# A change to a kernel

A Trainium2 kernel in Tile. Each change is traced through the code before it is run; then its result is given, and at the end why.

## The inputs

From the reference program:

~~~python
D_MODEL = 1024
BATCH = 1
SEQ = 512
DEPTH = 2
N_HEADS = 16
HEAD_DIM = D_MODEL // N_HEADS
D_FF = -(-8 * D_MODEL // (3 * 256)) * 256
N_A_LAYERS = DEPTH // 2
N_B_LAYERS = DEPTH - N_A_LAYERS
BLOCK = 128
ROPE_THETA = 10000.0
NORM_EPS = 1e-6
DILATED_BRANCHES = ((128, 1), (512, 4), (2048, 16))
N_A_LAYERS_2 = DEPTH // 2
N_B_LAYERS_2 = DEPTH - N_A_LAYERS_2
HG_HEADS = 8
HG_DIM = D_MODEL // HG_HEADS
HG_CHUNK = 32
SW_Q_HEADS = 16
SW_KV_HEADS = 4
SW_HEAD_DIM = D_MODEL // SW_Q_HEADS
SW_GROUP = SW_Q_HEADS // SW_KV_HEADS
SW_WINDOW = 128
REL_BUCKETS = 32
REL_MAX_DIST = 128
FFN_DIM = 2816
CONV_WIDTH = 3
ALPHA = (2.0 * DEPTH) ** 0.25
BETA = (8.0 * DEPTH) ** -0.25
LN_EPS = 1e-5
RMS_EPS = 1e-6
_drawn_inputs = setup_inputs
def setup_inputs(seed=0):
    out = dict(first_inputs(seed))
    for name, value in second_inputs(seed + 1).items():
        if name != "x":
            out[name + "_2"] = value
    return out
def setup_inputs(seed=0):
    import zlib
    import numpy as np
    out = dict(_drawn_inputs(seed))
    spreads = {}
    factors = {'norm_mix': 3.402,
     'norm_kv': 8.0,
     'norm_ffn': 3.038,
     'norm_final': 2.821,
     'hgrn_lb_logits_2': 4.947,
     'hgrn_gnorm_w_2': 29.438,
     'swa_sinks_2': 31.274,
     'rel_bias_2': 4.545,
     'ffn_conv_b_2': 8.0}
    for name, (base, spread) in spreads.items():
        noise = np.random.default_rng([zlib.crc32(name.encode()), seed]).standard_normal(out[name].shape)
        drawn = base * np.exp(spread * noise) if base else spread * noise
        out[name] = __import__('jax').numpy.asarray(drawn.astype(out[name].dtype))
    for name, factor in factors.items():
        out[name] = (out[name] * factor).astype(out[name].dtype)
    return out
~~~

## The kernel

This version passes the check below. Parts that the changes do not touch are left out, as marked.

~~~python
import math
from itertools import chain
import numpy as np
import concourse.bass as bass
from concourse import mybir
F32 = mybir.dt.float32
F32R = mybir.dt.float32r
I32 = mybir.dt.int32
U8 = mybir.dt.uint8
AF = mybir.ActivationFunctionType
ALU = mybir.AluOpType
PSUM = bass.MemoryType.PSUM
P = 128
S = 512
# ... lines 15 to 20 left out
LAG = 2
# ... lines 22 to 35 left out
def plan():
    out = []
    def cols(w, m, ks=range(KT), gain=None):
        out.append((w, [(k, m) for k in ks], gain))
# ... lines 40 to 62 left out
    for s in range(4):
        for c in (0, 1):
            cols("kv", 2 * s + c, gain="norm_kv")
            cols("q_b", 2 * s + c, gain="norm_mix1")
        rows("kv", 8 + 2 * s, gain="norm_kv")
# ... lines 68 to 102 left out
CONSTS = (("ident", 128), ("ntri", 128), ("causal", 128), ("cos", 512), ("sin", 512), ("lncount", 512),
# ... lines 104 to 110 left out
def _shape_constants():
# ... lines 112 to 116 left out
    put("ident", np.eye(P))
# ... lines 118 to 143 left out
def _lay_out(x, norm_mix, w_qkv_a, w_o_a, norm_kv, w_kv, w_q_b, w_o_b, norm_ffn, w_gate, w_up, w_down,
# ... lines 145 to 147 left out
    mats = {
        "qkv": w_qkv_a[0], "o_a": w_o_a[0], "kv": w_kv, "q_b": w_q_b[0], "o_b": w_o_b[0],
# ... lines 150 to 157 left out
    for i, (name, tiles, _) in enumerate(blocks):
# ... lines 159 to 180 left out
class Ring:
    def __init__(self, items):
        self.items, self.i = items, -1
    def next(self):
        self.i += 1
        return self.items[self.i % len(self.items)]
class Prog:
    def __init__(self, tc, A, out, stop=None):
        self.tc, self.nc, self.A, self.out, self.stop = tc, tc.nc, A, out, stop
    def defer(self, f):
        self.pend.append(f)
    def flush(self):
        pend, self.pend = self.pend, []
        for f in pend:
            f()
    def mm(self, out, l, r, start, stop=False):
        self.nc.tensor.matmul(out, lhsT=l, rhs=r, start=start, stop=True, skip_group_check=True)
    def warm(self, n):
        for _ in range(n):
            self.mm(self.bank[0][:, 0:P], self.ones, self.ones, True)
# ... lines 201 to 238 left out
    def w_lo(self, eng=None):
# ... lines 240 to 245 left out
        (eng or self.nc.vector).tensor_tensor(out=lo[:, 0:n], in0=st[:, 0:n], in1=hi[:, 0:n].bitcast(F32), op=ALU.subtract)
# ... lines 247 to 266 left out
    def mm3(self, out, lh, ll, rh, rl, start):
        self.mm(out, lh, rh, start)
        self.mm(out, ll, rh, False)
        self.mm(out, lh, rl, False)
    def cols(self, name, ks, rhs, bank, evac, grain=4, then=None):
        hi, lo = self.w_next(name)
        for t, k in enumerate(ks):
            c = slice(t * P, (t + 1) * P)
            self.mm3(bank, hi[:, c], lo[:, c], rhs[0][:, k, :], rhs[1][:, k, :], t == 0)
            if (t + 1) % grain == 0 and t + 1 < len(ks):
# ... lines 277 to 281 left out
    def cols_n(self, names, ks, rhs, banks, evacs, mid=None):
        wa = [self.w_next(n) for n in names]
        for t, k in enumerate(ks):
# ... lines 285 to 291 left out
    def first_cols(self, names, rhs, banks, evacs, scaled=None, ready=None, late=False):
# ... lines 293 to 309 left out
        self.flush()
        evacs[2](banks[2])
        self.flush()
    def rows(self, name, lhs, banks, evac, grain=16):
        wb = [self.w_next(name), self.w_next(name)]
        for i in range(4):
# ... lines 316 to 319 left out
            for k in range(KT):
# ... lines 321 to 323 left out
                self.mm(out, xh, hi[:, c], k == 0 and i % 2 == 0)
                self.mm(out, xl, hi[:, c], False)
                self.mm(out, xh, lo[:, c], False)
# ... lines 327 to 335 left out
    def half_unit(self, blk, rhs, bank, own=False):
# ... lines 337 to 342 left out
    def late_a(self, name, rhs, banks, evac, grain=4):
        for m in range(8):
            yield from self.cols(name, range(LATE), rhs, banks.next(), lambda b, m=m: evac(m, b), grain)
    def late_b(self, name, rhs, banks, evac, n=8 // LATE_M):
# ... lines 347 to 358 left out
        self.flush()
# ... lines 360 to 364 left out
    def late_end(self, name, rhs, g, b):
        run(self.late_b(name, rhs, Ring(self.bank[0:6]), self.ln_add, 1))
# ... lines 367 to 378 left out
    def weave(self, lin, n_lin, side, n_side, lead=0, first=0):
        done = 0
        for _ in range(lead):
            next(lin, None)
        for done in range(1, first + 1):
            next(side, None)
        for j in range(n_lin):
            next(lin, None)
# ... lines 387 to 389 left out
        run(lin)
        run(side)
    def pair_tiles(self, pool, o, p):
# ... lines 393 to 397 left out
        t = {n: [make(f"{n}{h}") for h in (0, 1)] for n in ("sk", "sq")}
        t["ql"] = make("ql")
        return t
    def pair_k(self, t, src, eng=None):
        nc = self.nc
        for h in (0, 1):
            own, oth = slice(64 * h, 64 * h + 64), slice(64 - 64 * h, 128 - 64 * h)
            nc.scalar.activation(out=t["sk"][h][own], in_=src[own], func=AF.Copy)
            self.defer(lambda h=h, own=own, oth=oth: (eng or nc.vector).tensor_tensor(
                out=t["sk"][h][oth], in0=src[own], in1=t["sk"][h][own].bitcast(F32), op=ALU.subtract))
    def pair_q(self, t, src, dup=None, eng=None):
        nc = self.nc
        for h in (0, 1):
            own, oth = slice(64 * h, 64 * h + 64), slice(64 - 64 * h, 128 - 64 * h)
            nc.scalar.activation(out=t["sq"][h][own], in_=src[own], func=AF.Copy)
            (dup or nc.vector).tensor_copy(out=t["sq"][h][oth], in_=src[own])
            self.defer(lambda h=h, own=own: (eng or nc.vector).tensor_tensor(
                out=t["ql"][own], in0=src[own], in1=t["sq"][h][own].bitcast(F32), op=ALU.subtract))
    def scores(self, out, t, h, lhs, ks, qs, start):
        own = slice(64 * h, 64 * h + 64)
        a = (t["sk"][h][:, ks], t["sq"][h][:, qs]), (t["sk"][h][own, ks], t["ql"][own, qs])
        for i, (k, q) in enumerate(a):
            self.mm(out, *((k, q) if lhs == "k" else (q, k)), start and i == 0)
    def split_act(self, dst, j, src, gain=None):
        nc = self.nc
        hi, lo = dst[0][:, j, :], dst[1][:, j, :]
        if gain is None:
            nc.scalar.activation(out=hi, in_=src, func=AF.Copy)
            self.defer(lambda: nc.vector.tensor_tensor(out=lo, in0=src, in1=hi.bitcast(F32), op=ALU.subtract))
        else:
            nc.scalar.activation(out=hi, in_=src, func=AF.Copy, scale=gain)
            self.defer(lambda: nc.vector.scalar_tensor_tensor(out=lo, in0=src, scalar=gain, in1=hi.bitcast(F32),
                                                              op0=ALU.mult, op1=ALU.subtract))
    def square_sum(self, m, src, eng):
        nc = self.nc
        if m == 0:
            nc.scalar.activation(out=self.acc, in_=src, func=AF.Square)
        else:
            sq = self.tmp.tile([P, S], F32, name="sq", bufs=3)
            nc.scalar.activation(out=sq, in_=src, func=AF.Square)
            self.defer(lambda: eng.tensor_tensor(out=self.acc, in0=self.acc, in1=sq, op=ALU.add))
# ... lines 439 to 453 left out
    def rms_stats(self):
        nc, bk, sm = self.nc, self.bank[7], self.small
        for i in range(4):
            self.mm(bk[:, 2 * i:2 * i + 2], self.acc[:, i * P:(i + 1) * P], self.ones[:, 0:2], i == 0)
        nc.vector.tensor_scalar(out=sm[:, 0:4], in0=bk[:, 0:8:2], scalar1=1.0 / 1024, scalar2=1e-6,
                                op0=ALU.mult, op1=ALU.add)
        run(self.rsqrt(self.r_tok, sm[:, 0:4], sm[:, 4:8]))
        for i in range(4):
            nc.vector.tensor_scalar(out=self.dg[:, i, :], in0=self.ident, scalar1=self.r_tok[:, i:i + 1], scalar2=None,
                                    op0=ALU.mult)
    def rms_bcast(self):
        bk = self.bank[7]
        for i in range(4):
            self.mm(bk[:, i * P:(i + 1) * P], self.ones, self.dg[:, i, :], i == 0)
        self.nc.scalar.activation(out=self.r_bc, in_=bk, func=AF.Copy)
    def ln_shift(self, m, banks):
        nc = self.nc
        if m == 1:
            bk = banks.next()
            self.mm(bk, self.mean_w, self.x[:, 0, :], True)
            nc.scalar.activation(out=self.r_bc, in_=bk, func=AF.Copy)
        for j in {0: (), 1: (0, 1)}.get(m, (m,)):
            nc.gpsimd.tensor_tensor(out=self.x[:, j, :], in0=self.x[:, j, :], in1=self.r_bc, op=ALU.subtract)
    def ln_add(self, m, bank, cs=slice(0, S), direct=False):
        nc, x, n = self.nc, self.x[:, m, cs], cs.stop - cs.start
        nc.vector.tensor_tensor(out=x, in0=x, in1=bank[:, 0:n], op=ALU.add)
        self.flush()
        if direct:
            sq = self.tmp.tile([P, S], F32, name="sq", bufs=3)[:, 0:n]
            nc.scalar.activation(out=sq, in_=x, func=AF.Square)
            self.direct = (x, sq)
# ... lines 485 to 489 left out
        else:
            nc.gpsimd.tensor_tensor(out=acc1, in0=acc1, in1=x, op=ALU.add)
            sq = self.tmp.tile([P, S], F32, name="sq", bufs=3)[:, 0:n]
            nc.scalar.activation(out=sq, in_=x, func=AF.Square)
            self.defer(lambda: nc.vector.tensor_tensor(out=acc, in0=acc, in1=sq, op=ALU.add))
    def ln_stats(self, hf):
        nc, ve, bk = self.nc, self.nc.vector, self.bank[7]
        for i in (0, 1):
            ts, td = slice((2 * hf + i) * P, (2 * hf + i + 1) * P), slice(i * P, (i + 1) * P)
            for c, acc in ((0, self.acc1), (2, self.acc)):
                self.mm(bk[:, 4 * i + c:4 * i + c + 2], acc[:, ts], self.avg, i + c == 0)
                if self.direct:
                    self.mm(bk[:, 4 * i + c:4 * i + c + 2], self.direct[c // 2][:, td], self.avg, False)
        mu, ms = bk[:, 0:8:4], bk[:, 2:8:4]
# ... lines 504 to 509 left out
        ve.scalar_tensor_tensor(out=v, in0=ms, scalar=1e-5, in1=t, op0=ALU.add, op1=ALU.subtract)
# ... lines 511 to 513 left out
        for i in (0, 1):
            ve.tensor_scalar(out=self.dg[:, 2 * hf + i, :], in0=self.ident, scalar1=r[:, i:i + 1], scalar2=None, op0=ALU.mult)
        yield
        for i in (0, 1):
            ve.tensor_scalar(out=self.dg2[:, 2 * hf + i, :], in0=self.ident, scalar1=m_[:, i:i + 1], scalar2=None, op0=ALU.mult)
        yield
    def ln_bcast(self, hf):
        bk = self.bank[6 + hf]
        for a, d in ((0, self.dg), (256, self.dg2)):
            for i in (0, 1):
                self.mm(bk[:, a + i * P:a + (i + 1) * P], self.ones, d[:, 2 * hf + i, :], a + i == 0)
        cs = slice(256 * hf, 256 * hf + 256)
        self.nc.scalar.activation(out=self.acc[:, cs], in_=bk[:, 0:256], func=AF.Copy)
        self.nc.scalar.activation(out=self.r_bc[:, cs], in_=bk[:, 256:512], func=AF.Copy)
    def ln_apply(self, hf):
# ... lines 529 to 531 left out
        def scale(m):
# ... lines 533 to 535 left out
            eng.tensor_tensor(out=t, in0=t, in1=self.r_bc[:, cs], op=ALU.subtract)
        def affine(m):
            t, x = ts.pop(m), self.x[:, m, cs]
            gm, bm = self.vec(g, m), self.vec(b, m)
            if split:
# ... lines 541 to 546 left out
                self.defer(lambda: nc.vector.tensor_tensor(out=lo, in0=x, in1=hi.bitcast(F32), op=ALU.subtract))
# ... lines 548 to 550 left out
        for m in range(KT + 1):
            if m < KT:
                scale(m)
            self.flush()
# ... lines 555 to 557 left out
        self.flush()
        yield
    def layer_norm(self, units, frees, g, b, split=True, table=None):
# ... lines 561 to 563 left out
        ring = Ring(self.bank[0:6])
        nu = len(units)
        for hf in (0, 1):
# ... lines 567 to 587 left out
            self.flush()
# ... lines 589 to 591 left out
    def bridge(self, units, third, done, fill=()):
# ... lines 593 to 611 left out
        for ks, us in ((range(1, 4), units[:2]), (range(4), units[2:]), (range(4, KT), units)):
            for k in ks:
# ... lines 614 to 648 left out
    def add_res(self, m, bank):
        self.nc.vector.tensor_tensor(out=self.x[:, m, :], in0=self.x[:, m, :], in1=bank, op=ALU.add)
        self.flush()
    def add_alpha(self, m, bank):
        self.nc.vector.scalar_tensor_tensor(out=self.x[:, m, :], in0=self.x[:, m, :], scalar=ALPHA, in1=bank,
                                            op0=ALU.mult, op1=ALU.add)
        self.flush()
    def setup(self):
# ... lines 657 to 664 left out
        self.bank = [self.ps.tile([P, S], F32, name=f"bank{i}") for i in range(8)]
        self.vecs = f.tile([P, NVEC], F32, name="vecs")
        self.ident = f.tile([P, P], F32, name="ident")
# ... lines 668 to 676 left out
        self.load_const(self.ident, "ident")
# ... lines 678 to 690 left out
    def setup2(self):
# ... lines 692 to 696 left out
        nc.vector.tensor_tensor(out=t[:, 8:16], in0=l0, in1=t[:, 0:8], op=ALU.subtract)
        nc.vector.tensor_tensor(out=t[:, 16:24], in0=l1, in1=t[:, 0:8], op=ALU.subtract)
# ... lines 699 to 717 left out
    def rel_rows(self, heads):
        nc = self.nc
        for h in heads:
            bk = self.bank[3 + h % 2]
            self.mm(bk[:, 0:384], self.rel[:, h:h + 1].to_broadcast([33, P]), self.hot, True)
            r = self.tmp.tile([P, S], F32, name="sq", bufs=3)[:, 0:384]
            nc.scalar.activation(out=r, in_=bk[:, 0:384], func=AF.Copy)
            nc.sync.dma_start(out=self.A["rel_scratch"][h], in_=r)
    def stick(self):
        nc = self.nc
        lin, zr = Ring(self.bank[0:2] + self.bank[7:]), Ring(self.bank[2:6])
        with self.tc.tile_pool(name="stick", bufs=1) as pool:
# ... lines 730 to 738 left out
            def ev_q(s, c):
                def f(bank):
                    t = self.tmp.tile([P, S], F32, name="sq", bufs=3)
# ... lines 742 to 745 left out
            def ev_k(s, c):
                def f(bank):
                    t = self.tmp.tile([P, S], F32, name="sq", bufs=3)
# ... lines 749 to 756 left out
            def group(s):
                vs[s] = pool.tile([P, 4, 256], F32, name="v", bufs=2)
                ev = [ev_q(s, 0), ev_q(s, 1), ev_k(s, 0), ev_k(s, 1)]
                if s == 0:
                    yield from self.first_cols(("qkv",) * 3, self.xn, self.bank[2:5], ev[:3], late=True)
                    nc.vector.tensor_copy(out=identr, in_=self.ident)
# ... lines 763 to 765 left out
                for e in ev[3 if s == 0 else 0:]:
                    yield from self.cols("qkv", range(KT), self.xn, lin.next(), e, then=self.flush)
            def values(s):
                yield from self.rows("qkv", self.xn, lin, ev_v(s), 8)
            UN = (((2, 0), (3, 256)), ((1, 0),), ((0, 0),))
            UOFF, UW = (0, 384, 768), (384, 384, 512)
# ... lines 772 to 774 left out
            def s1(p, u):
# ... lines 776 to 778 left out
                banks = [zr.next(), zr.next()]
# ... lines 780 to 783 left out
                for n, (j, o0) in enumerate(UN[u]):
                    for h in (0, 1):
                        self.mm(banks[h][:, o0:o0 + P], identr, causal, False)
                W, off = UW[u], UOFF[u]
                es = st[p, u, "e"] = []
                for h in (0, 1):
                    e = pool.tile([P, S], F32, name="e", bufs=2)
                    nc.scalar.activation(out=e[:, 0:W], in_=banks[h][:, 0:W], func=AF.Abs)
                    nc.scalar.activation(out=e[:, 0:W], in_=e[:, 0:W], func=AF.Exp, scale=-1.0)
                    nc.scalar.activation(out=e[:, 0:W], in_=e[:, 0:W], func=AF.Ln, bias=1.0)
                    es.append(e)
            def s1b(p, u):
                W, off, banks = UW[u], UOFF[u], st[p, u]
                for h, e in enumerate(st.pop((p, u, "e"))):
                    sp = pool.tile([P, S], F32, name="sp", bufs=2)
                    nc.vector.scalar_tensor_tensor(out=sp[:, 0:W], in0=banks[h][:, 0:W], scalar=0.0, in1=e[:, 0:W],
                                                   op0=ALU.max, op1=ALU.add)
                    hi, lo, _ = st[p][h]
                    nc.vector.tensor_copy(out=hi[:, off:off + W], in_=sp[:, 0:W])
                    nc.vector.tensor_tensor(out=lo[:, off:off + W], in0=sp[:, 0:W], in1=hi[:, off:off + W].bitcast(F32),
                                            op=ALU.subtract)
            def s2(p, u):
                banks = st.pop((p, u))
                W, off = UW[u], UOFF[u]
                for h in (0, 1):
                    for j, o0 in UN[u]:
                        for part in (0, 1):
                            sp = st[p][h][part]
                            n = S - P * j
                            self.mm(banks[h][:, o0:o0 + n], ntri, sp[:, JOFF[j]:JOFF[j] + n], False)
                            for jj in range(j + 1, 4):
                                n = S - P * jj
                                b0 = o0 + P * (jj - j)
                                self.mm(banks[h][:, b0:b0 + n], nones, sp[:, JOFF[jj]:JOFF[jj] + n], False)
                for h in (0, 1):
                    nc.scalar.activation(out=st[p][h][2][:, off:off + W], in_=banks[h][:, 0:W], func=AF.Exp)
            def s3(p):
                v = vs[p // 2]
                ob = self.bank[6]
                for n, j in enumerate((0, 1, 2, 3)):
                    for h in (0, 1):
                        hv = (2 * (p % 2) + h) * 64
                        self.mm(ob[64 * h:64 * h + 64, P * j:S], v[:, j, hv:hv + 64],
                                st[p][h][2][:, JOFF[j]:JOFF[j] + S - P * j], n == 0)
                nc.scalar.activation(out=o[0][:, p, :], in_=ob, func=AF.Copy)
                nc.vector.tensor_tensor(out=o[1][:, p, :], in0=ob, in1=o[0][:, p, :].bitcast(F32), op=ALU.subtract)
# ... lines 830 to 844 left out
            self.weave(chain(values(3), self.late_a("o_a", o, lin, self.add_res)), 4 + LATE_N, steps(18, 26), 8)
# ... lines 846 to 848 left out
            run(self.late_b("o_a", o, Ring(self.bank[0:6]), fin))
    def swiglu(self, l, gain_next):
        nc = self.nc
        lin = Ring(self.bank[0:6])
        with self.tc.tile_pool(name="ffn", bufs=1) as pool:
            h = (pool.tile([P, 8, S], F32R, name="hh"), pool.tile([P, 8, S], F32R, name="hl"))
            hold = {}
            def ev_g(bank):
# ... lines 857 to 860 left out
                self.flush()
# ... lines 862 to 868 left out
            for ci, (f0, nf) in enumerate(CHUNKS):
                evs = [e for i in range(nf) for e in ((f"gate{l}", ev_g), (f"up{l}", ev_u(i)))]
                if ci == 0:
                    run(self.first_cols([n for n, _ in evs[:3]], self.xn, [lin.next() for _ in range(3)],
                                        [e for _, e in evs[:3]]))
                    evs = evs[3:]
                for n, e in evs:
                    run(self.cols(n, range(KT), self.xn, lin.next(), e))
# ... lines 877 to 882 left out
                self.flush()
                d = f"down{l}"
                run(self.cols_n((d, d), range(nf), h, (lin.next(), lin.next()), (ev(0), ev(1))))
                for m in range(2, 8):
                    run(self.cols(d, range(nf), h, lin.next(), ev(m)))
                self.flush()
    def dilated(self):
        nc = self.nc
        lin, zr, tr = Ring(self.bank[0:2] + self.bank[7:]), Ring(self.bank[2:4]), Ring(self.bank[4:6])
        nc.scalar.preload_act_table_set("natural_log_exp_and_others")
        with self.tc.tile_pool(name="dil", bufs=1) as pool:
# ... lines 894 to 903 left out
            def tick(n=1):
                self.flush()
# ... lines 906 to 910 left out
            def ev_rope(p, part):
                def f(bank):
# ... lines 913 to 917 left out
                    d = self.tmp.tile([P, S], F32, name="sq", bufs=3)
                    nc.vector.scalar_tensor_tensor(out=t2, in0=bank, scalar=scale, in1=sinr, op0=ALU.mult, op1=ALU.mult)
                    for a in range(0, P, 32):
                        dst, src = t3[a:a + 32, :], t2[a ^ 32:(a ^ 32) + 32, :]
                        if p:
                            nc.sync.dma_start(out=dst, in_=src)
                        elif a < SWA:
                            nc.scalar.activation(out=dst, in_=src, func=AF.Copy)
                        else:
                            nc.vector.tensor_copy(out=dst, in_=src)
# ... lines 928 to 942 left out
            def group(s):
                ev = [(n, ev_rope(2 * s + c, part)) for c in (0, 1) for part, n in enumerate(("kv", "q_b"))]
# ... lines 945 to 947 left out
                for n, e in ev[3 if s == 0 else 0:]:
                    yield from self.cols(n, range(KT), self.xn, lin.next(), e, 2)
            def values(s):
                vs[s] = pool.tile([P, 4, 256], F32, name="v", bufs=2)
                yield from self.rows("kv", self.xn, lin, ev_v(s), RG)
# ... lines 953 to 957 left out
            def d1(p, i):
                W = P * (i + 1)
                if i == 0:
                    st[p] = pool.tile([P, 20, P], F32, name="wT", bufs=2)
                banks = (zr.next(), zr.next())
                for h in (0, 1):
                    self.scores(banks[h][:, 0:W], qk[p], h, "q", slice(0, W), slice(P * i, P * i + P), True)
                sm = pool.tile([P, 6], F32, name="sm", bufs=3)
                pr = [pool.tile([P, S], F32, name=f"pr{h}", bufs=LAG + 1) for h in (0, 1)]
                for h in (0, 1):
                    nc.vector.tensor_tensor_reduce(out=pr[h][:, 0:W], in0=banks[h][:, 0:W],
# ... lines 969 to 971 left out
                for h in (0, 1):
                    nc.scalar.activation(out=pr[h][:, 0:W], in_=pr[h][:, 0:W], func=AF.Exp, bias=sm[:, 2 + h:3 + h],
                                         accum_out=sm[:, 4 + h:5 + h])
                st[p, i] = (pr, sm, W)
            def dn(p, i):
                pr, sm, W = st[p, i]
                nc.vector.reciprocal(out=sm[:, 4:6], in_=sm[:, 4:6])
                for h in (0, 1):
                    nc.vector.tensor_scalar(out=pr[h][:, 0:W], in0=pr[h][:, 0:W], scalar1=sm[:, 4 + h:5 + h], scalar2=None,
                                            op0=ALU.mult)
            def d2(p, i):
                pr, _, _ = st.pop((p, i))
                for h in (0, 1):
                    bk = tr.next()
                    for j in range(i + 1):
                        nc.tensor.transpose(bk[:, P * j:P * j + P], pr[h][:, P * j:P * j + P], self.ident)
                    dst = st[p][:, 7 + 3 * i:8 + 4 * i] if h else st[p][:, i:4 * i + 1:3]
                    src = bk[:, 0:P * i + P].rearrange("p (j c) -> p j c", c=P)
                    if h:
                        nc.vector.tensor_copy(out=dst, in_=src)
                    else:
                        nc.scalar.activation(out=dst, in_=src, func=AF.Copy)
            def d3(p):
                v, ob = vs[p // 2], self.bank[6]
                for j in range(4):
                    for h in (0, 1):
                        hv = (2 * (p % 2) + h) * 64
                        self.mm(ob[64 * h:64 * h + 64, P * j:S], v[:, j, hv:hv + 64],
                                st[p][:, 7 + 4 * j:17 + j:3] if h else st[p][:, 4 * j:3 * j + 4], j == 0)
                nc.scalar.activation(out=o[0][:, p, :], in_=ob, func=AF.Copy)
                nc.vector.tensor_tensor(out=o[1][:, p, :], in0=ob, in1=o[0][:, p, :].bitcast(F32), op=ALU.subtract)
# ... lines 1003 to 1014 left out
            self.flush()
            for s in range(1, 4):
                self.weave(ticked(chain(values(s - 1), group(s))), 24 - LEAD * (s == 1), steps(8 * s - 8, 8 * s), 8, LEAD * (s == 1), FST * (s == 1))
            self.weave(ticked(chain(values(3), self.late_a("o_b", o, lin, self.add_res))), 8 + LATE_N, steps(24, 33 + LAG), 9 + LAG)
# ... lines 1019 to 1021 left out
            run(self.late_b("o_b", o, Ring(self.bank[0:6]), fin))
    def hgrn(self):
        nc = self.nc
        lin = Ring(self.bank[0:3])
        with self.tc.tile_pool(name="hgrn", bufs=1) as pool:
# ... lines 1027 to 1029 left out
            nc.vector.tensor_copy(out=eye, in_=self.ident)
# ... lines 1031 to 1036 left out
            def ev_q(g, c):
                def f(bank):
                    self.flush()
# ... lines 1040 to 1043 left out
                    self.defer(lambda: nc.vector.tensor_tensor(out=hd[g]["q"][:, c, :], in0=a, in1=s_, op=ALU.mult))
                return f
            def ev_f(g, c):
                hh = 2 * g + c
                def f(bank):
                    self.flush()
# ... lines 1050 to 1058 left out
                    self.defer(late)
# ... lines 1060 to 1065 left out
            def ev_g(g, c):
                def f(bank):
                    self.flush()
# ... lines 1069 to 1072 left out
                    self.defer(lambda: nc.vector.scalar_tensor_tensor(
                        out=hd[g]["g"][:, c, :], in0=a, scalar=self.vec("gnorm"), in1=s_, op0=ALU.mult, op1=ALU.mult))
                return f
            def group(g):
# ... lines 1077 to 1085 left out
                for e in ev[3 if g == 0 else 0:]:
                    yield from self.cols("hg_in", range(KT), self.xn, lin.next(), e)
            def rest(g):
                hd[g]["v"] = pool.tile([P, 4, 256], F32, name="hv", bufs=1)
                hd[g]["g"] = pool.tile([P, 2, S], F32, name="hg", bufs=1)
                yield from self.rows("hg_in", self.xn, lin, ev_v(g))
                for c in (0, 1):
                    yield from self.cols("hg_in", range(KT), self.xn, lin.next(), ev_g(g, c))
            def scan(g):
                self.flush()
# ... lines 1096 to 1099 left out
                ring = Ring(self.bank[3:6])
                bks = []
                for h in (0, 1):
                    bk = ring.next()
                    for i in range(4):
                        ts = slice(P * i, P * i + P)
                        self.mm(bk[:, ts], k[:, h, ts], q[:, h, ts], i == 0)
                    bks.append(bk)
# ... lines 1108 to 1115 left out
                for l in range(9):
                    w = 1 << l
                    bk = ring.next()
                    self.flush()
                    if l < 7:
                        for h in (0, 1):
                            for i in range(4):
                                c0 = 256 * h + 64 * i
                                r = q[:, h, P * i:P * i + P].rearrange("p (b two w) -> p b two w", two=2, w=w)[:, :, 1, :]
                                self.mm(bk[:, c0:c0 + 64].rearrange("p (b w) -> p b w", w=w), k[:, h, P * i:P * i + P], r,
                                        h + i == 0)
                    elif l == 7:
                        for h in (0, 1):
                            for i in (0, 1):
                                c0 = 256 * h + P * i
                                self.mm(bk[:, c0:c0 + P], k[:, h, 256 * i:256 * i + P], q[:, h, 256 * i + P:256 * i + 256],
                                        h + i == 0)
                    else:
                        for h in (0, 1):
                            bk = ring.next()
                            for i in (0, 1):
                                self.mm(bk[:, 256 * i:256 * i + 256], k[:, h, P * i:P * i + P], q[:, h, 256:S], i == 0)
                            nc.scalar.activation(out=so2[:, h].rearrange("p b c -> p (b c)"), in_=bk, func=AF.Copy)
                    if l < 8:
                        qv = qf.rearrange("p (n two w) -> p n two w", two=2, w=w)
                        kv = kf.rearrange("p (n two w) -> p n two w", two=2, w=w)
                        tv = T.rearrange("p (n two) -> p n two", two=2)
                        n = 512 // w
                        nc.gpsimd.tensor_tensor(out=kv[:, :, 0, :], in0=kv[:, :, 0, :],
# ... lines 1145 to 1150 left out
                    if l < 7:
                        nc.vector.copy_predicated(
                            out=so.rearrange("p a (b two w) -> p a b two w", two=2, w=w)[:, :, :, 1, :],
                            mask=lvl[:, l, :].rearrange("p (b w) -> p b w", w=w).unsqueeze(1).to_broadcast([P, 8, 64 // w, w]),
                            data=bk.rearrange("p (a b w) -> p a b w", a=8, w=w))
                    elif l == 7:
                        nc.scalar.activation(out=so1.rearrange("p a b c -> p (a b c)"), in_=bk, func=AF.Copy)
                    yield
                ob = [self.bank[6], self.bank[7]]
                for h in (0, 1):
                    vh = slice(P * h, P * h + P)
                    self.mm(ob[h][:, 0:P], v[:, 0, vh], so[:, 4 * h, :], True)
                    self.mm(ob[h][:, P:256], v[:, 0, vh], so1[:, h, 0, :], False)
                    self.mm(ob[h][:, 256:S], v[:, 0, vh], so2[:, h, 0, :], False)
                    self.mm(ob[h][:, P:256], v[:, 1, vh], so[:, 4 * h + 1, :], False)
                    self.mm(ob[h][:, 256:S], v[:, 1, vh], so2[:, h, 1, :], False)
                    self.mm(ob[h][:, 256:384], v[:, 2, vh], so[:, 4 * h + 2, :], False)
                    self.mm(ob[h][:, 384:S], v[:, 2, vh], so1[:, h, 1, :], False)
                    self.mm(ob[h][:, 384:S], v[:, 3, vh], so[:, 4 * h + 3, :], False)
                nrm = []
                for h in (0, 1):
                    sq = self.tmp.tile([P, S], F32, name="sq", bufs=3)
                    nc.scalar.activation(out=sq, in_=ob[h], func=AF.Square)
                    nrm.append(sq)
                yield
                bks = []
                for h in (0, 1):
                    bk = ring.next()
                    self.mm(bk, self.ones, nrm[h], True)
                    bks.append(bk)
                nc.scalar.preload_act_table_set("natural_log_exp_and_others")
                for h in (0, 1):
                    nc.scalar.activation(out=nrm[h], in_=bks[h], func=AF.Ln, scale=1.0 / P, bias=self.eps6)
                for h in (0, 1):
                    nc.scalar.activation(out=nrm[h], in_=nrm[h], func=AF.Exp, scale=-0.5)
                self.flush()
                for h in (0, 1):
                    t = pool.tile([P, S], F32, name="a", bufs=2)
                    nc.vector.tensor_tensor(out=t, in0=ob[h], in1=nrm[h], op=ALU.mult)
                    nc.vector.tensor_tensor(out=t, in0=t, in1=d["g"][:, h, :], op=ALU.mult)
                    self.split_act(o, 2 * g + h, t)
                self.flush()
                yield
            run(group(0))
            self.flush()
            for g in range(1, 4):
                self.weave(chain(rest(g - 1), group(g)), 14, scan(g - 1), 12)
            self.weave(chain(rest(3), self.late_ln("hg_out", o, lin)), 3 + LATE_N, scan(3), 12)
            self.late_end("hg_out", o, "ln_mix_g0", "ln_mix_b0")
    def conv_ffn(self, l, last, fill=()):
        nc = self.nc
        lin = Ring(self.bank[0:6])
        with self.tc.tile_pool(name="cffn", bufs=1) as pool:
            h = (pool.tile([P, 8, S], F32R, name="hh"), pool.tile([P, 8, S], F32R, name="hl"))
            hold = {}
            def conv(bank, f, name):
                t = pool.tile([P, S], F32, name=name, bufs=2)
                nc.scalar.activation(out=t, in_=bank, func=AF.Identity, scale=self.vec(f"cw{l}2", f), bias=self.vec(f"cb{l}", f))
                for tap, sh in ((1, 1), (0, 2)):
                    nc.vector.scalar_tensor_tensor(out=t[:, sh:S], in0=bank[:, 0:S - sh], scalar=self.vec(f"cw{l}{tap}", f),
                                                   in1=t[:, sh:S], op0=ALU.mult, op1=ALU.add)
                return t
            def ev_a(f):
                def fn(bank):
                    t = conv(bank, f, "a")
                    self.flush()
                    nc.scalar.activation(out=t, in_=t, func=AF.Silu)
                    hold["a"] = t
                return fn
            def ev_b(f, i):
                def fn(bank):
                    t = conv(bank, FT + f, "b")
                    nc.vector.tensor_tensor(out=t, in0=t, in1=hold["a"], op=ALU.mult)
                    self.split_act(h, i, t)
                return fn
            for ci, (f0, nf) in enumerate(CHUNKS):
                evs = [e for i in range(nf) for e in (ev_a(f0 + i), ev_b(f0 + i, i))]
                if ci == 0:
                    banks = [lin.next() for _ in range(3)]
                    unit = lambda n: self.half_unit(self.w_next(f"fi{l}"), self.xn, banks[n])
                    self.bridge([unit(0), unit(1)], lambda: unit(2),
                                [lambda e=e, bank=bank: e(bank) for e, bank in zip(evs, banks)], fill)
                    evs = evs[3:]
                for e in evs:
                    run(self.cols(f"fi{l}", range(KT), self.xn, lin.next(), e))
                def ev(m):
                    def f(bank):
                        if ci == 0:
                            self.add_alpha(m, bank)
                        elif ci == 1:
                            self.add_res(m, bank)
                            self.ln_shift(m, lin)
                        else:
                            self.ln_add(m, bank)
                    return f
                self.flush()
                d = f"fo{l}"
                run(self.cols_n((d, d), range(nf), h, (lin.next(), lin.next()), (ev(0), ev(1))))
                for m in range(2, 8 if ci < 2 else 5):
                    run(self.cols(d, range(nf), h, lin.next(), ev(m)))
                self.flush()
            blks = [self.w_next(d) for _ in range(3)]
            units = [(5 + n, nf, lambda bank, n=n: self.half_unit(blks[n], h, bank, True)) for n in range(3)]
            self.layer_norm(units, [0, 1, 2], f"ln_ffn_g{l}", f"ln_ffn_b{l}", split=not last,
                            table=None if last else "natural_log_exp_and_others")
            if last:
# ... lines 1257 to 1263 stand in the diff
            bias = {}
            def load_bias(p):
                bias[p] = pool.tile([P, 2, 256], F32, name="bias", bufs=3)
                for h in (0, 1):
                    src = bass.AP(tensor=scr.tensor, offset=scr[2 * p + h].offset + 127, ap=[[383, P], [1, 256]])
                    nc.sync.dma_start(out=bias[p][:, h, :], in_=src)
            load_bias(0)
            load_bias(1)
            sink = pool.tile([P, 16], F32, name="sink")
            nc.sync.dma_start(out=sink, in_=self.A["sinks"].to_broadcast([P, 16]))
            sk = [pool.tile([P, 4, S], F32R, name=f"sk{h}") for h in (0, 1)]
            v = pool.tile([P, 4, 256], F32, name="v")
            part = [pool.tile([P, S], F32R, name=f"qp{i}") for i in range(5)]
            sets = ((part[3], o[0][:, 7, :], o[1][:, 7, :]), part[0:3], (part[4], o[0][:, 6, :], o[1][:, 6, :]))
            halves = slice(0, 64), slice(64, 128)
            st = {}
            def ev_k(c):
                def f(bank):
                    for n, own in enumerate(halves):
                        for h, dst in enumerate(halves):
                            nc.scalar.activation(out=sk[h][dst, 2 * c + n, :], in_=bank[own, :], func=AF.Copy)
                    for n, own in enumerate(halves):
                        hi = sk[n][own, 2 * c + n, :].bitcast(F32)
                        for h, dst in enumerate(halves):
                            nc.vector.tensor_tensor(out=sk[1 - h][dst, 2 * c + n, :], in0=bank[own, :], in1=hi, op=ALU.subtract)
                return f
            def ev_v(i, bank):
                nc.scalar.activation(out=v[:, i, :], in_=bank, func=AF.Copy)
            def ev_q(p):
                def f(bank):
                    sq, ql = sets[p % 3][0:2], sets[p % 3][2]
                    for h, own in enumerate(halves):
                        nc.scalar.activation(out=sq[h][own], in_=bank[own, :], func=AF.Copy, scale=0.125)
                        nc.gpsimd.tensor_copy(out=sq[h][halves[1 - h]], in_=sq[h][own])
                        self.defer(lambda h=h, own=own: nc.vector.scalar_tensor_tensor(
                            out=ql[own], in0=bank[own, :], scalar=0.125, in1=sq[h][own].bitcast(F32), op0=ALU.mult, op1=ALU.subtract))
                return f
            def d1(p, i):
                sq, ql, kv = sets[p % 3][0:2], sets[p % 3][2], p // 2
                j0 = max(i - 1, 0)
                W = (i - j0 + 1) * P
                if i == 0:
# ... lines 1306 to 1315 stand in the diff
                for h in (0, 1):
                    snk = sink[:, 2 * p + h:2 * p + h + 1]
                    nc.vector.tensor_copy(out=pr[h][:, W:W + 1], in_=snk)
                    nc.vector.tensor_tensor_reduce(out=pr[h][:, 0:W], in0=banks[h][:, 0:W],
                                                   in1=bias[p][:, h, 256 - W:256], scale=1.0, scalar=snk,
                                                   op0=ALU.add, op1=ALU.max, accum_out=sm[:, h:h + 1])
                nc.vector.tensor_scalar(out=sm[:, 2:4], in0=sm[:, 0:2], scalar1=-1.0, scalar2=None, op0=ALU.mult)
                for h in (0, 1):
                    nc.scalar.activation(out=pr[h][:, 0:W + 1], in_=pr[h][:, 0:W + 1], func=AF.Exp,
                                         bias=sm[:, 2 + h:3 + h], accum_out=sm[:, 4 + h:5 + h])
                st[p, i] = (pr, sm, W)
            def dn(p, i):
                pr, sm, W = st[p, i]
                nc.vector.reciprocal(out=sm[:, 4:6], in_=sm[:, 4:6])
                for h in (0, 1):
                    nc.vector.tensor_scalar(out=pr[h][:, 0:W], in0=pr[h][:, 0:W], scalar1=sm[:, 4 + h:5 + h], scalar2=None,
                                            op0=ALU.mult)
            def d2(p, i):
# ... lines 1334 to 1344 stand in the diff
                    nc.scalar.activation(out=dst, in_=src, func=AF.Copy)
            def d3(p):
                ob, kv = self.bank[6], p // 2
                for j in range(4):
                    n = min(256, S - P * j)
                    for h in (0, 1):
# ... lines 1351 to 1357 stand in the diff
                    if WLAG <= t < len(units) + WLAG:
# ... lines 1359 to 1364 stand in the diff
                        d3(units[t - WLAG - 1][0])
                    yield
            def qgen(a, b):
                for m in range(a, b):
                    yield from self.cols("swq", range(KT), self.xn, lin.next(), ev_q(m), 2, self.flush)
            wk, wv = self.w_next("skv"), [self.w_next("skv")]
            bk, bv = self.bank[2], [self.bank[0], self.bank[1]]
            def row(i):
                def f(k, cs):
                    hi, lo = wv[k // 4]
                    c = slice((k % 4) * 256, (k % 4 + 1) * 256)
                    ts = slice(cs.start + i * P, cs.start + (i + 1) * P)
                    out = bv[cs.start // 256][:, 256 * i:256 * i + 256]
                    xh, xl = self.xn[0][:, k, ts], self.xn[1][:, k, ts]
                    self.mm(out, xh, hi[:, c], k == 0 and i == 0)
                    self.mm(out, xl, hi[:, c], False)
                    self.mm(out, xh, lo[:, c], False)
                return f
            def v_out(hf):
                for i in (0, 1):
                    ev_v(2 * hf + i, bv[hf][:, 256 * i:256 * i + 256])
            def third():
                wv.append(self.w_next("skv"))
                return row(1)
            self.bridge([self.half_unit(wk, self.xn, bk), row(0)], third,
                        [lambda: ev_k(0)(bk), lambda: v_out(0), lambda: v_out(1)], range(8, 16))
            run(self.cols("skv", range(KT), self.xn, self.bank[3], ev_k(1)))
# ... lines 1392 to 1397 stand in the diff
        with tc.tile_pool(name="fix", bufs=1) as self.fix, tc.tile_pool(name="ring", bufs=3) as self.ring, \
                tc.tile_pool(name="tmp", bufs=2) as self.tmp, tc.tile_pool(name="ps", bufs=1, space=PSUM) as self.ps:
            with tc.manual_schedule():
                self.setup()
                self.warm(22)
                for m in range(KT):
                    if m < 2:
                        self.w_hi()
                        self.w_lo()
                    self.split_act(self.xn, m, self.x[:, m, :], self.vec("norm_mix0", m))
                    self.flush()
                    if m > 2:
                        self.square_sum(m - 3, self.x[:, m - 3, :], nc.gpsimd)
                self.w_hi()
                self.w_lo()
                for m in range(KT - 3, KT):
                    self.square_sum(m, self.x[:, m, :], nc.gpsimd)
                self.flush()
                def block(parts):
                    for name, f in parts:
                        f()
                        if name == self.stop and name != "ln_ffn1":
                            if self.ln_rest:
                                self.ln_tail()
                            for m in range(KT):
                                nc.sync.dma_start(out=self.out[:, m, :], in_=self.x[:, m, :])
                            return True
                if block((("attn0", self.stick), ("ffn0", lambda: self.swiglu(0, None)), ("attn1", self.dilated),
                          ("ffn1", lambda: self.swiglu(1, "norm_final")))):
                    return
                with tc.tile_pool(name="fix2", bufs=1) as self.fix2:
                    self.setup2()
                    self.rel_setup()
                    block((("ln_mix0", self.hgrn), ("ln_ffn0", lambda: self.conv_ffn(0, False, range(0, 8))), ("ln_mix1", self.window),
                           ("ln_ffn1", lambda: self.conv_ffn(1, True))))
def run(g):
    for _ in g:
        pass
def kernel(**inputs):
    import concourse.bacc as bacc
    import concourse.tile as tile
    from concourse.bass_utils import run_bass_kernel_spmd
    arrays = {"in_" + k: v for k, v in _lay_out(**{k: np.asarray(v) for k, v in inputs.items()}).items()}
    nc = bacc.Bacc("TRN2", target_bir_lowering=False, num_devices=1)
    A = {k[3:]: nc.dram_tensor(k, v.shape, mybir.dt.from_np(v.dtype), kind="ExternalInput").ap() for k, v in arrays.items()}
    out = nc.dram_tensor("out_0_dram", (P, KT, S), F32, kind="ExternalOutput").ap()
    with tile.TileContext(nc) as tc:
        with tc.tile_pool(name="dram", bufs=1, space=bass.MemoryType.DRAM) as dp:
            A["rel_scratch"] = dp.tile([16, P, 384], F32, name="rel_scratch")
            Prog(tc, A, out).build()
    r = run_bass_kernel_spmd(nc, [arrays], core_ids=[0])
    y = r.results[0]["out_0_dram"]
    return np.ascontiguousarray(y.transpose(1, 0, 2).reshape(KT * P, S).T)[None]
~~~

## The check

Each version is built for the chip and then run in the instruction-level simulator with its race detector on. The run must end, and the outputs must be finite and agree with the reference within bounds. A version can fail by a data race, a semaphore race, a deadlock, NaN or inf, wrong values, a read of memory that it has not written, or a refusal by the build. The simulator fills memory that was never written with NaN and refuses most reads of bytes that still belong to an earlier tile. Tile gives a tile its slot at its first write; tiles of one tag take their slots in the order in which the code first writes them, while other ready work may be reordered; a deadlock over slots is found when the kernel is built. The race detector takes semaphore waits and drains, with what follows from them, as order. Queue order serves between TensorE's matmuls and transposes, except in the row-tile case below; on another engine it does not order a compute instruction's write after an earlier compute instruction's read, whatever the distance. It also counts as data races, when nothing orders them, two engines on one PSUM bank and 32-partition quadrant, reads included; two matmuls from different row tiles of one tiling mode into one bank and quadrant; and two Pool instructions in which different Q7 cores both read or both write the same 16 partitions, the cores being counted from each operand's start partition. A wait on an engine's compute instruction covers its earlier compute instructions. Most reads of SBUF or PSUM bytes last written under another tensor's name are refused, padding included.

## Change 1, to the kernel above

~~~diff
--- before.py
+++ after.py
@@ -1257,7 +1257,7 @@
                 self.ln_tail()
     def window(self):
         nc = self.nc
-        lin, zr, tr = Ring(self.bank[0:2]), Ring(self.bank[2:4] + [self.bank[5], self.bank[7]]), self.bank[4]
+        lin, zr, tr = Ring(self.bank[0:2]), Ring(self.bank[2:4] + self.bank[5:6]), Ring([self.bank[4], self.bank[7]])
         with self.tc.tile_pool(name="win", bufs=1) as pool:
             o = (pool.tile([P, KT, S], F32R, name="oh"), pool.tile([P, KT, S], F32R, name="ol"))
             scr = self.A["rel_scratch"]
@@ -1306,10 +1306,11 @@
                     st[p] = pool.tile([P, 14, P], F32, name="wT", bufs=2)
                     if p < 6:
                         load_bias(p + 2)
-                banks = (zr.next(), zr.next())
+                bank = zr.next()
+                banks = bank[:, 0:256], bank[:, 256:512]
                 qs, ks = slice(P * i, P * i + P), slice(P * j0, P * j0 + W)
                 for h, own in enumerate(halves):
-                    self.mm(banks[h][:, 0:W], sq[h][:, qs], sk[h][:, kv, ks], True)
+                    self.mm(banks[h][:, 0:W], sq[h][:, qs], sk[h][:, kv, ks], h == 0)
                     self.mm(banks[h][:, 0:W], ql[own, qs], sk[h][own, kv, ks], False)
                 sm = pool.tile([P, 6], F32, name="sm", bufs=3)
                 pr = [pool.tile([P, 257], F32, name=f"pr{h}", bufs=WLAG + 1) for h in (0, 1)]
@@ -1334,11 +1335,12 @@
                 pr, _, _ = st.pop((p, i))
                 j0 = max(i - 1, 0)
                 W = P * (i + 1 - j0)
+                bk = tr.next()
                 for h in (0, 1):
                     for a in range(0, W, P):
-                        nc.tensor.transpose(tr[:, 256 * h + a:256 * h + a + P], pr[h][:, a:a + P], self.ident)
+                        nc.tensor.transpose(bk[:, 256 * h + a:256 * h + a + P], pr[h][:, a:a + P], self.ident)
                 dst = st[p].rearrange("p (h b) c -> p h (b c)", h=2)[:, :, 256 * i + P - W:256 * i + P]
-                src = tr.rearrange("p (h c) -> p h c", h=2)[:, :, 0:W]
+                src = bk.rearrange("p (h c) -> p h c", h=2)[:, :, 0:W]
                 if i % 2:
                     nc.vector.tensor_copy(out=dst, in_=src)
                 else:
@@ -1351,7 +1353,7 @@
                         self.mm(ob[64 * h:64 * h + 64, P * j:P * j + n], v[:, j, 64 * kv:64 * kv + 64],
                                 st[p][:, 7 * h + 2 * j:7 * h + 2 * j + n // P], j == 0)
                 nc.scalar.activation(out=o[0][:, p, :], in_=ob, func=AF.Copy)
-                nc.vector.tensor_tensor(out=o[1][:, p, :], in0=ob, in1=o[0][:, p, :].bitcast(F32), op=ALU.subtract)
+                self.defer(lambda: nc.vector.tensor_tensor(out=o[1][:, p, :], in0=ob, in1=o[0][:, p, :].bitcast(F32), op=ALU.subtract))
             units = [(p, i) for p in range(8) for i in range(4)]
             def steps(a, b):
                 for t in range(a, b):
@@ -1359,6 +1361,7 @@
                         d2(*units[t - WLAG])
                     if t < len(units):
                         d1(*units[t])
+                    self.flush()
                     if 1 <= t <= len(units):
                         dn(*units[t - 1])
                     if t > WLAG and units[t - WLAG - 1][1] == 3:
@@ -1392,6 +1395,7 @@
             run(qgen(0, 2))
             self.weave(qgen(2, 8), 24, steps(0, 26), 26)
             self.weave(self.late_ln("swo", o, lin), 16, steps(26, 33 + WLAG), 7 + WLAG)
+            self.flush()
             self.late_end("swo", o, "ln_mix_g1", "ln_mix_b1")
     def build(self):
         tc, nc = self.tc, self.nc
~~~

### Trace

**Step 1, the hunks.**
- `window` header: `zr` goes from banks 2,3,5,7 to banks 2,3,5. `tr` goes from bank 4 to a ring of banks 4,7. `lin` stays 0,1.
- `d1`: one bank per unit, head 0 in columns 0:256 and head 1 in 256:512. `start` becomes `h == 0`.
- `d2`: `bk = tr.next()` replaces `tr` in the transposes and in `src`.
- `d3`: the subtraction into `o[1][:, p, :]` is deferred.
- `steps`: a `self.flush()` stands after `d1` and before `dn`.
- `window` tail: a `self.flush()` stands before `late_end`.

**Step 2, ring arithmetic.** Before, units took (2,3),(5,7),(2,3) and so on. Now unit 0 takes bank 2, unit 1 bank 3, unit 2 bank 5, unit 3 bank 2, unit 15 bank 2 and unit 31 bank 3. The transposes of unit 0 take bank 4, unit 1 bank 7, unit 31 bank 7. `self.bank[5:6]` is a list, so the concatenation is legal. Bank 6 holds `d3` output and banks 0,1 the query projections. The rings do not meet.

**Step 3, shapes in `d1`.** `banks = bank[:, 0:256], bank[:, 256:512]`. At i=0, W=128, giving columns 0:128 and 256:384. At i=1..3, W=256, giving 0:256 and 256:512. Each output lies within one 2 KiB bank. `tensor_tensor_reduce` reads `banks[h][:, 0:W]` from PSUM and `bias` from SBUF, so it has one PSUM tensor input as before. `snk` is a pointer scalar.

**Step 4, written bits.** Does head 1, started with `False`, add onto old scores? The order is: head 0 hi (start), head 0 `ql` (add), head 1 hi (no start), head 1 `ql` (add). The PSUM page of the Trainium skill states that a `first_mm` matmul clears the bits of the whole bank on the quadrants it writes. M is 128 query rows, so all four quadrants are cleared. Head 1 hi finds clear bits at 256:256+W and overwrites; its `ql` matmul then adds. Columns 384:512 at i=0 are neither written nor read. When bank 2 comes round at unit 3, the start of head 0 clears again. No second start falls inside a unit, so the partial sums survive.

**Step 5, row tiles.** `self.mm(banks[h][:, 0:W], ql[own, qs], sk[h][own, kv, ks], False)` contracts over 64 partitions: 0-63 for h=0 and 64-127 for h=1. Those are row tiles 0 and 64 of one mode, and they now write the same bank and the same four quadrants, though different columns. Before, they had two banks. Could the two run together? Issue order in unit 1 (bank 3) is:
- full 128-row matmul to 0:256,
- row tile 0 to 0:256,
- full 128-row matmul `sq[1]`,`sk[1]` to 256:512,
- row tile 64 to 256:512.

The two small matmuls are not neighbours. The full one between them uses every row group, those of tile 0 and those of tile 64. It is not a different row tile of the same mode as either, so queue order applies from tile 0 to the full one, and again from the full one to tile 64. That chain orders the pair. The exception for row tiles would bite if the two `ql` matmuls were adjacent, or if only other row-tile work stood between them. The residual doubt is a detector that compares the pair without the chain; the printed rules call a wait-free queue edge valid outside row tiles, and the chain consists of such edges.

**Step 6, across units.** After unit t's tile 64 comes unit t+1's full matmul at h=0, in another bank. Bank 2 returns three units later, with full matmuls and transposes between. The `d2` transposes contract over 128 partitions. No new row-tile pair appears here.

**Step 7, engines on one bank.** Does VectorE read head 0 while TensorE writes head 1 in the same bank? All four matmuls are traced before the reads, in the same PSUM tensor and bank. Same-bank pairs of two engines are serialised inside a tensor, so the head 0 read waits for the last matmul. Reuse waits for both reduces in the same way. Bank 7 has its transpose writes followed by one evacuation: VectorE for odd i, ScalarE for even. With i even on bank 4 and odd on bank 7 the reader per bank is fixed.

**Step 8, bank 7 with other users.** `d2` now holds bank 7 beyond the last `d1`, to t=31+WLAG, while `late_ln` runs. The lines of `late_ln` are left out. In `hgrn`, though, `late_ln` is woven with `scan(3)`, which holds `ob` in banks 6 and 7 over a yield, so there it does not overwrite bank 7. In `window` each bank's contents are consumed in the `d2` call that wrote them, with no yield inside. All `steps` finish in `run(side)` before `late_end` reaches the statistics.

**Step 9, the `d2` source.** `src = bk.rearrange(...)[:, :, 0:W]` covers exactly 256*h+a for a below W. At W=128 that is 0:128 and 256:384, all transposed just before. `bk` is a float32 bank like `tr`.

**Step 10, the deferred `o[1]`.** `ob` and `p` are locals of the `d3` call, so late evaluation cannot pick up another p. `d3(0)` at t=4+WLAG is deferred; the next step flushes it, long before `d3(1)` rewrites bank 6 four steps later. Could an interleaved `ev_q` be harmed? Its deferred `ql` writes could at most come earlier through the new flush, and their inputs are already emitted.

**Step 11, readers of `o[1]`.** `late_ln` reads low k first. `d3(5)` falls at t=24+WLAG. The definition of WLAG, the value of LATE and the body of `late_ln` are left out. If WLAG is 1, `d3(5)` sits at t=25, the last step of the first weave, and its subtraction is pending as `late_ln` starts. `weave` closes with `run(lin)` over `qgen`, whose `cols` carries `self.flush` as `then`. With 24 pulls for 6 columns of 4 grains, that generator may still have its tail to run; where `then` fires is in left-out lines. If it does not fire there, k=5 could be read before it is written. Lower k are flushed by earlier steps. With a larger WLAG, `d3(5)` lies in the second weave. The printed lines show no certain early read.

**Step 12, the end.** `d3(7)` runs in the last step and leaves its subtraction pending. The added `self.flush()` emits it before `late_end` reads `o[1][:, 7, :]`. Parts 6 and 7 of `o` also serve as query scratch: p=5 uses slot 6 and p=6 uses slot 7. `d3(6)` and `d3(7)` come after the last `d1` of those p, and a deferred write only moves later.

**Step 13, weighing.** The bit protocol, ring counts, shapes and engine order close. The riskiest new access is the pair of 64-row `ql` matmuls sharing a bank; it is closed by the full-array `sq[h]`,`sk[h]` matmul issued between them. Second is the deferred low part at the border of the two weaves. The forecast is a pass, with a PSUM data race as the main alternative.

Verdict before the run: it passes the check (chance of passing: 66 in 100).

### Result

The version failed with a data race.

~~~text
PsumBankConflict: PSUM bank conflict (core 0): PE WRITE(bank2_80) and the earlier PE WRITE(bank2_80) both use PSUM bank 2, partitions 0-31, and nothing orders them: the earlier instruction is PE instruction #9655 and engine PE is only synchronized with PE instructions through #9623. PSUM collision: two Tensor Engine matmuls from different row tiles (stationary operands at SBUF partitions 0 and 64, tiling mode 64x128) write the same PSUM bank quadrant (partitions 0-127 and 0-127) without ordering. The PE array runs different row tiles of one tiling mode concurrently; on trn2 this is NRT error 1004 (PSUM_COLLISION) at 4 or more fp32 columns per matmul and silently wrong sums at 1-2 columns.
Prior Instruction I-14540 :  PE Matmult out=[dt.float32@bank2_80_set:[[512, 128], [1, 128]]] in=[dt.float32r@sk0_14099_set:[[2048, 64], [1, 128]], dt.float32r@ol_14090_set+3584:[[4096, 64], [1, 128]]] start_tensor_calc=False stop_tensor_calc=True tile_size=(64, 128) tile_position=(0, 0) 
Current Instruction I-14542 :  PE Matmult out=[dt.float32@bank2_80_set+256:[[512, 128], [1, 128]]] in=[dt.float32r@sk1_14100_set+131072:[[2048, 64], [1, 128]], dt.float32r@ol_14090_set+265728:[[4096, 64], [1, 128]]] start_tensor_calc=False stop_tensor_calc=True tile_size=(64, 128) tile_position=(64, 0)  update:S[PE_49]+=10
~~~

## Trying a fix

Step 5 raised this fault and dismissed it. The earlier write I-14540 is head 0's `ql` matmul (tile_position (0, 0)); the current I-14542 is head 1's (tile_position (64, 0), bank2 +256). The full-array matmul issued between them supplies no order: PE is synchronized only through #9623, short of #9655. A repair must keep the two row tiles out of one bank between evacuations, still at one bank per unit on average.

~~~diff
--- before.py
+++ after.py
@@ -1307,9 +1307,10 @@
                     if p < 6:
                         load_bias(p + 2)
-                bank = zr.next()
-                banks = bank[:, 0:256], bank[:, 256:512]
+                if i % 2 == 0:
+                    st["z"] = (zr.next(), zr.next())
+                banks = [b[:, 256 * (i % 2):256 * (i % 2) + 256] for b in st["z"]]
                 qs, ks = slice(P * i, P * i + P), slice(P * j0, P * j0 + W)
                 for h, own in enumerate(halves):
-                    self.mm(banks[h][:, 0:W], sq[h][:, qs], sk[h][:, kv, ks], h == 0)
+                    self.mm(banks[h][:, 0:W], sq[h][:, qs], sk[h][:, kv, ks], i % 2 == 0)
                     self.mm(banks[h][:, 0:W], ql[own, qs], sk[h][own, kv, ks], False)
                 sm = pool.tile([P, 6], F32, name="sm", bufs=3)
~~~

Two units share two banks, one per head, so each bank sees one row tile until its reads. Even units start and clear the bits; odd units overwrite clear columns 256:512. The ring of three swaps heads on reuse, but that write waits for VectorE reads which waited for the old `ql` matmuls. New risk: odd-unit writes beside even-unit reads, which same-bank tracking serialises. The deferred `o[1]` part at the weave border remains the main doubt. Chance of passing: 80 in 100.

The patched version passed the check.

The pass confirms that one row tile per bank between evacuations satisfies the check; the patched version was not run on a chip. A semaphore wait between the two tiles would meet the rule as well, so separate banks are one repair and not, as the plan above says, the only one. The patch cures the fault and keeps bank 7 for transposes. It gives up a separate bank for each unit: an odd unit's matmuls now wait for the even unit's VectorE reads of the same two banks. No other printed place needs mending.

## Why change 1 failed

The deciding rule is in the check: queue order does not serve across row tiles of one tiling mode, and the conflict is counted per bank and quadrant, so disjoint columns do not help. Before the change, two `zr.next()` calls on a ring of four gave head 0 bank 2 or 5 and head 1 bank 3 or 7, so the tiles never met. For the chip, the PSUM page of the Trainium skill measures error 1004 for two such writes; whether these two collide with a full-array matmul issued between them was not run.

The trace in hindsight. Step 5 went wrong. It found the exact pair and then closed it with "That chain orders the pair". The check says "Queue order serves between TensorE's matmuls and transposes, except in the row-tile case below". Asking which semaphore wait orders head 1's `ql` matmul after head 0's would have shown none: the `for h, own in enumerate(halves)` loop only issues matmuls, and the reads of the bank come after it.

Step 6 leaned on the same idea for the return of bank 2 three units later. There the real order comes from the `tensor_tensor_reduce` reads, for which the next writer of the bank must wait. The patched version relies on that same wait when its ring of three hands a bank from one head to the other. Step 13 repeated the false closure.

The deferred `o[1]` write that Step 11 doubted remains in the patched version, which passed.

To carry over. When a change packs matmuls from different row tiles of one tiling mode, here 64-row operands at partitions 0 and 64, into one PSUM bank and quadrant, look for a semaphore wait or a drain that orders them, directly or through another engine's reads. Neither disjoint columns nor a full-array matmul issued in between counts as order for the checker.
